# A change to a kernel

A Trainium2 kernel in raw Bass. Each change is traced through the code before it is run; then its result is given, and at the end why.

## The inputs

From the reference program:

~~~python
D_MODEL = 1024
BATCH = 1
SEQ = 256
DEPTH = 2
GRID_W = 64
CTX_LEN = 256
HEAD_DIM = 64
ATTN_WIDTH = D_MODEL // 2
N_Q_HEADS = ATTN_WIDTH // HEAD_DIM
N_KV_HEADS = N_Q_HEADS // 4
GQA_GROUP = N_Q_HEADS // N_KV_HEADS
KV_WIDTH = N_KV_HEADS * HEAD_DIM
POOL_WINDOWS = (2, 4, 8, 16)
N_POOL_GROUPS = len(POOL_WINDOWS)
POOL_WIDTH = D_MODEL // 4
POOL_GROUP = POOL_WIDTH // N_POOL_GROUPS
N_FOURIER_GROUPS = 4
FOURIER_WIDTH = D_MODEL // 4
FOURIER_GROUP = FOURIER_WIDTH // N_FOURIER_GROUPS
MIX_WIDTH = ATTN_WIDTH + POOL_WIDTH + FOURIER_WIDTH
Q_END = ATTN_WIDTH
K_END = Q_END + KV_WIDTH
KV_END = K_END + KV_WIDTH
POOL_END = KV_END + POOL_WIDTH
IN_WIDTH = POOL_END + FOURIER_WIDTH
D_FF = -(-8 * D_MODEL // (3 * 256)) * 256
Q_BLOCK = 128
ROPE_THETA = 10000.0
EPS = 1e-6
DEPTH_2 = 1
D_MIX = D_MODEL
D_ATT = D_MIX // 2
ATT_HEAD_DIM = 64
ATT_HEADS = D_ATT // ATT_HEAD_DIM
D_MLSTM = D_MIX - D_ATT
MLSTM_HEADS = 4
MLSTM_HEAD_DIM = D_MLSTM // MLSTM_HEADS
def setup_inputs(seed=0):
    out = dict(first_inputs(seed))
    for name, value in second_inputs(seed + 1).items():
        if name != "x":
            out[name + "_2"] = value
    return out
def setup_inputs(seed=0):
    import zlib
    import numpy as np
    out = dict(_drawn_inputs(seed))
    spreads = {}
    factors = {'b_ada': 2.732,
     'g_mix': 4.772,
     'g_ffn': 2.847,
     'q_gain': 8.0,
     'k_gain': 8.0,
     'pool_scale': 6.508,
     'b_ada_2': 3.596,
     'norm1_g_2': 8.0,
     'conv_b_2': 64.0,
     'attn_out_g_2': 8.0,
     'mlstm_out_g_2': 8.0,
     'norm2_g_2': 8.0,
     'b_rg_2': 8.0,
     'b_re_2': 34.337,
     'norm_f_g_2': 8.755}
    for name, (base, spread) in spreads.items():
        noise = np.random.default_rng([zlib.crc32(name.encode()), seed]).standard_normal(out[name].shape)
        drawn = base * np.exp(spread * noise) if base else spread * noise
        out[name] = jnp.asarray(drawn.astype(out[name].dtype))
    for name, factor in factors.items():
        out[name] = (out[name] * factor).astype(out[name].dtype)
    return out
~~~

## The kernel

This version passes the check below. Parts that the changes do not touch are left out, as marked.

~~~python
import numpy as np
import concourse.bass as bass
from concourse import mybir
F32 = mybir.dt.float32
F32R = mybir.dt.float32r
BF16 = mybir.dt.bfloat16
I32 = mybir.dt.int32
U32 = mybir.dt.uint32
ALU = mybir.AluOpType
ACT = mybir.ActivationFunctionType
AX = mybir.AxisListType
D = 1024
# ... lines 13 to 16 left out
N_EXP = 32
CAP = 32
N_EXTRA = 15
BATCH = 8
N_BLOCKS = N_EXP + N_EXTRA
# ... lines 22 to 101 left out
        self.slot, self.landed, self.fill, self.used, self.after = slot, landed, fill, None, None
# ... lines 103 to 114 left out
        load.after, self.inside[k] = self.inside[k], load
# ... lines 116 to 119 left out
        self.parts, self.n, self.N, self.out, self.pair, self.bank, self.after = parts, n, N, None, pair, None, None
def fm(ap, k):
    return ap.rearrange("p (k n) -> p k n", k=k)
def block_program(nc, A):
# ... lines 124 to 148 left out
    ONES = at("ONES", [128, 128], F32, oS + 3072)
# ... lines 150 to 154 left out
    EB = at("EB", [128, 8], F32, oS + 6784)
# ... lines 156 to 215 left out
    WS4 = at("WS4", [128, N_BLOCKS], F32, oZ + 7168)
    PW = at("PW", [128, 4, 128], F32, oG + 14 * KB)
    QW2 = at("QW2", [128, 4, N_BLOCKS], F32, oH + 31 * KB + 256)
# ... lines 219 to 226 left out
    SLOT = [at(f"SLOT{i}", [128, 2, 256], F32, oH + 16 * KB + 2 * KB * i) for i in range(2)]
# ... lines 228 to 237 left out
    PS = [nc.alloc_psum_tensor(f"ps{i}", [128, 512], F32) for i in range(8)]
# ... lines 239 to 261 left out
    s_rtp, s_rta, s_rtd, s_zero, s_close, s_g2, s_rs, d_nf = (
        sem(n) for n in ("s_rtp", "s_rta", "s_rtd", "s_zero", "s_close", "s_g2", "s_rs", "d_nf"))
# ... lines 264 to 266 left out
    s_cvt, s_warm, s_wd, s_gn = sem("s_cvt"), sem("s_warm"), sem("s_wd"), sem("s_gn")
# ... lines 268 to 459 left out
        tile.bank = out % 4 if out is not None else t % 4 if j < 0 else j if j < 4 else (j - 4) % 3 if j < N_IN2 else (j - N_IN2) % 4
        tile.after = last_in.get(tile.bank)
# ... lines 462 to 504 left out
    def dve_start(e):
        e.memset(ONES[:, :], 1.0).then_inc(s_init, 1)
        e.memset(WPF[:, :, :], 0.0).then_inc(s_init, 1)
        e.memset(EB[:, :], EPS).then_inc(s_init, 1)
# ... lines 509 to 516 left out
    def act_start(e):
# ... lines 518 to 523 left out
        e.activation(SC[:, :, 0:3], VEC[:, 0:24].rearrange("p (j k) -> p k j", j=3), ACT.Silu).then_inc(s_sc, 1)
# ... lines 525 to 681 left out
    def pe_first_sum(e, k):
        e.wait_ge(*square_done(0, k))
        e.matmul(PS[5][:, :], ONES[:, :], square_of(0, k)[:, :], start=(k == 0), stop=(k == KT - 1)).then_inc(s_sum, 1)
    def pe_sum(e, n, N):
        for c, (count, value) in enumerate(((s_acc, 5 * n), square_done(n, 6))):
            e.wait_ge(count, value)
            for s in range(STREAMS[n]):
                src = square_of(n, 6) if c else TMP[1]
                last = e.matmul(PS[5 - s][:, 0:256], ONES[:, :], src[:, stream(s)], start=(c == 0), stop=False)
            last.then_inc(s_sum, 1)
    def pe_last_sum(e, n):
        for s in range(STREAMS[n]):
# ... lines 694 to 697 left out
            e.matmul(PS[5 - s][:, 0:256], ONES[:, :], square_of(n, 7)[:, stream(s)], start=False, stop=True).then_inc(s_sum, 1)
    def act_warm(e, w):
        if w:
            e.wait_ge(s_warm, w)
        e.activation(EB[:, 1:2], ONES[:, 0:1], ACT.Ln).then_inc(s_warm, 1)
    def act_rstd(e, n, N, w):
# ... lines 704 to 706 left out
        for s, part in enumerate(parts):
            e.wait_ge(s_sum, summed(n, s))
            e.activation(rb[:, part], PS[5 - s][:, 0:part.stop - part.start], ACT.Ln, bias=EB[:, 0:1], scale=1.0 / D).then_inc(s_ln, 1)
# ... lines 710 to 933 left out
    def pe_linear(e, t0, n, xh, xl, ready, after=None, mid=None, begun=0):
# ... lines 935 to 945 left out
    def linear(split, e, t0, n, after=None, begun=0, then=None):
# ... lines 947 to 964 left out
    def act_linear(e, t0, n, after=None, begun=0, then=None):
        linear(act_split, e, t0, n, after, begun, then)
    def dve_linear(e, t0, n, after=None, begun=0, then=None):
# ... lines 968 to 993 left out
        elif j in (6, 7):
            dst, src = streams_in(ZP[j - 6], N // 256), src.rearrange("p (s n) -> p s n", n=256)
        elif j in (1, 8, 9):
# ... lines 997 to 1099 left out
    def act_head_root(e, i, queries):
# ... lines 1101 to 1104 left out
        e.activation(root, sums, ACT.Ln, bias=EB[0:128 if queries else 32, 0:1], scale=1.0 / 64).then_inc(s_kq, 1)
        e.wait_ge(s_kq, c + 1)
        e.activation(root, root, ACT.Exp, scale=-0.5).then_inc(s_kq, 1)
    def dve_head_pick(e, i):
# ... lines 1109 to 1112 left out
        for h in range(2):
            e.tensor_scalar(HPK[:, 64 * h:64 * h + 64], ONES[:, 0:64], HPR[:, h:h + 1], None, ALU.mult).then_inc(s_hpk, 1)
# ... lines 1115 to 1297 left out
        bank = PS[4]
# ... lines 1299 to 1527 left out
    for i in range(2):
        end = (32, 48)[i]
        for j in range(4):
            bank_free[first_of["out", i] + j] = (s_ex, end - 2) if j < 2 else (s_pt, end)
    def act_gu(e, i, half, j):
# ... lines 1533 to 1535 left out
        if j % 2 == 0:
# ... lines 1537 to 1539 left out
            e.activation(T, bank_of(t)[:, 0:N], ACT.Silu).then_inc(s_silu, 1)
# ... lines 1541 to 1712 left out
    def sp_positions(e):
        e.wait_ge(s_mx, MIXED[1])
        e.dma_start(POSI[:, :], A["positions_2"][0].partition_broadcast(128)).then_inc(d_two, 16)
        e.dma_start(EB[:, 2:4], A["k_two"][:, B_FREQ:B_FREQ + 2]).then_inc(d_two, 16)
        for j in range(2):
            e.dma_start(EB[0:4, 4 + j:5 + j], A["b_gate_2"][0][4 * j:4 * j + 4].rearrange("(h o) -> h o", o=1)).then_inc(d_two, 16)
# ... lines 1719 to 1726 left out
    def dve_angles(e):
# ... lines 1728 to 1730 left out
        e.tensor_scalar(ang, ang, EB[:, 2:3], None, ALU.mult).then_inc(s_tab, 1)
# ... lines 1732 to 1768 left out
        elif name in ("va", "v"):
# ... lines 1770 to 1790 left out
    def act_silu2(e, h):
        e.wait_ge(s_cvt, 6 * h + 6)
        for c in (h, 4 + h):
            e.activation(QK2[:, c, :], QK2[:, c, :], ACT.Silu).then_inc(s_cvs, 1)
# ... lines 1795 to 1806 left out
    def dve_gates(e):
        t = first_of["in2"] + 4
        e.wait_ge(s_mm, t + 1)
        for x, dst in enumerate((GI, GF)):
            e.tensor_scalar(dst[:, :], bank_of(t)[32 * x:32 * x + 4, 0:256], EB[0:4, 4 + x:5 + x], None, ALU.add).then_inc(s_gt, 1)
# ... lines 1812 to 1892 left out
    def dve_in2_end(e, j):
        if j == 6:
            dve_ada(e, 8)
        if j == 5:
            e.memset(QKM[:, :, 0:3], 0.0).then_inc(s_tab, 1)
            for h in range(4):
                e.tensor_scalar(SEL[:, h, :], ONES[0:4, :], ident[0:4, h:h + 1], None, ALU.mult).then_inc(s_tab, 1)
# ... lines 1900 to 1947 left out
    def act_gates(e):
# ... lines 1949 to 1953 left out
        e.activation(ab, ab, ACT.Ln, bias=ONES[0:4, 0:1]).then_inc(s_mla, 1)
# ... lines 1955 to 1972 left out
    def act_roots(e):
        e.wait_ge(s_hnm, 5)
        e.activation(RSA[:, :], PS[4][:, 0:256], ACT.Ln, bias=EB[:, 0:1], scale=1.0 / 64).then_inc(s_hln, 1)
# ... lines 1976 to 1979 left out
    def act_head_log(e, h):
        ss = ST[:, 8 + 2 * h:12 + 2 * h]
        e.wait_ge(s_hq, 2 * h + 4)
        e.activation(ss, ss, ACT.Ln, bias=EB[:, 0:1], scale=1.0 / 128).then_inc(s_hr, 1)
# ... lines 1984 to 1987 left out
    def dve_gate_sums(e):
        ones4 = ONES[0:4, 0:128]
# ... lines 1990 to 2078 left out
    def pe_state(e, h):
# ... lines 2080 to 2083 left out
        e.matmul(PS[3][:, 384:385], KW[:, h, :], ONES[:, 0:1], start=True, stop=True).then_inc(s_mc, 1)
    def pe_heads(e, h):
# ... lines 2086 to 2096 left out
        for c in range(2):
            sl = slice(128 * c, 128 * c + 128)
            last = e.matmul(PS[5][:, 256 + c:257 + c], SWt[:, h, sl], ONES[:, 0:1], start=True, stop=(c == 0))
# ... lines 2100 to 2155 left out
    def pe_router_rows(e):
# ... lines 2157 to 2159 left out
        e.matmul(PS[4][:, 256:292], ONES[:, :], TS[:, :], start=True, stop=True).then_inc(s_fp, 1)
# ... lines 2161 to 2213 left out
    def act_second(e):
# ... lines 2215 to 2227 left out
        def after(j):
            if j == 3:
                e.wait_ge(s_warm, 6)
                e.activation(EB[:, 1:2], ONES[:, 0:1], ACT.Sqrt).then_inc(s_warm, 1)
# ... lines 2232 to 2273 left out
            ap = ap.rearrange("p (a b c) -> p a b c", a=shape[0], b=shape[1])
        return ap
    LG, G8, MX, MXE = small(2, 36), small(2, 8), small(2, 8), small(2, 8)
    IX, IXE = small(2, 8), small(2, 8)
    EG, GW, GIF, OG, EP, E8 = small(2, 4), small(2), small(2), small(2, 4), small(2, 32), small(2, 8)
    R1, RD, WGT, IDF = small(2), small(2), small(2, 2), small(2, 2)
    AA, A01, PR = small(4, 32), small(2, 32), small(4, 32)
    PP, S0, S1b, BIG, GS, BLK, POS = (small(4) for _ in range(7))
    IND, XI, TX, BS, EIA = small(32), small(32), small(32), small(2, 32), small(32)
    GSB, PM = small(6, 4), small(N_BLOCKS)
    TJ = at("TJ", [128, 2, N_EXTRA, 32], F32, oG + 10 * KB)
    iota = TWO[:, B_IOTA:B_IOTA + 256]
    bmod = TWO[:, B_MOD:B_MOD + 128]
    w_src = (A["w1_2"][0], A["w3_2"][0], A["w2_2"][0])
    class Experts:
        def __init__(self, tag, base, n, rooms):
            self.base, self.n, self.rooms = base, n, rooms
            names = ("slot", "gath", "xg", "used", "u", "tu", "si", "h", "y", "st1", "st", "gb")
            (self.slot, self.gath, self.xg, self.used, self.u, self.tu, self.si, self.h, self.y, self.st1, self.st, self.gb) = (
                sem(f"s_{tag}_{name}") for name in names)
    LOADS = 6
    def expert_view(b, j):
        src = w_src[(0, 1, 0, 1, 2, 2)[j]]
        if j < 4:
            return src[b].rearrange("(p k) n -> p k n", k=8)[:, 4 * (j // 2):4 * (j // 2) + 4, :], 4
        return src[b][256 * (j - 4):256 * (j - 4) + 256].rearrange("(p k) n -> p k n", k=2), 2
    X0 = Experts("e", 0, N_EXP, [])
    MORE = ((o2 + 8320, (s_mld, 24)), *((oS + 6816 + 8 * KB * q, (s_mm, t2 + 2)) for q in range(3)), (oH + 8 * KB, (s_mm, t2 + 5)),
            (oG, (s_mm, N_TILES)), (oX, (s_rtp, 1)), (oX + 8 * KB, (s_rtp, 1)), (oZ + 8 * KB, (s_r5, 3)))
    ONCE = 4
    d_more = [sem(f"d_more{q}") for q in range(len(MORE))]
    R += [at(f"R{SLOTS + q}", [128, 2048], F32, off) for q, (off, _) in enumerate(MORE)]
    latest = {}
    for q in range(len(MORE)):
        latest[SLOTS + q] = Load(SLOTS + q, 0, None)
        latest[SLOTS + q].used = MORE[q][1]
    order = [(b, j) for b in range(N_EXP - 2) for j in range(LOADS)]
    order += [(N_EXP - 2 + x, j) for js in (range(4), range(4, 6)) for x in range(2) for j in js]
    def more_load(l, k):
        src, kn = expert_view(*order[l])
        landed_at = d_ring[k] if k < SLOTS else d_more[k - SLOTS]
        load = Load(k, latest[k].landed + 16, lambda e, k: e.dma_start(fm(R[k][:, :], kn), src).then_inc(landed_at, 16))
        load.after, latest[k] = latest[k], load
        load.used = (X0.used, l + 1)
        ring.loads.append(load)
        X0.rooms.append((k, landed_at, load.landed))
    d_halves = sem("d_halves")
    HALVES = [at(f"RH{x}", [128, 2, 512], F32, off) for x, off in enumerate((oG + 10 * KB, oZ + 16 * KB))]
    def halves_load(l):
        b, j = order[l]
        src, kn = expert_view(b, j)
        read_by = Load(SLOTS + len(MORE), 0, None)
        read_by.used = (s_rtp, 2)
        def fill(e, k):
            for x in range(2):
                e.dma_start(HALVES[x][:, :, :], src[:, 2 * x:2 * x + 2, :]).then_inc(d_halves, 16)
        load = Load(SLOTS + len(MORE), 32, fill)
        load.after, load.used = read_by, (X0.used, l + 1)
        ring.loads.append(load)
        X0.rooms.append((None, d_halves, 32))
        return l
    for k in range(SLOTS):
        latest[k] = ring.inside[k]
    by_split = sorted((k for k in range(SLOTS) if k not in (third.slot, fourth.slot)), key=lambda k: latest[k].used[1])
    places = by_split[:4] + [third.slot, by_split[4], SLOTS, by_split[5]] + list(range(SLOTS + 1, SLOTS + ONCE)) + [fourth.slot]
    places += by_split[6:] + list(range(SLOTS + ONCE, SLOTS + len(MORE)))
    for l, k in enumerate(places):
        more_load(l, k)
    in_halves = halves_load(len(places))
    turn = [k for k in places if k != SLOTS + ONCE]
    for l in range(in_halves + 1, LOADS * N_EXP):
        more_load(l, turn[(l - in_halves - 1) % len(turn)])
    gain_follows = ring.loads[-LOADS * (N_EXP - 8)]
    X1 = Experts("x", N_EXP, N_EXTRA, [(l % SLOTS, d_ring[l % SLOTS], latest[l % SLOTS].landed + 16 * (l // SLOTS + 1))
                                       for l in range(LOADS * N_EXTRA)])
    class Count:
        def __init__(self, n):
            self.n = n
        def up(self):
            self.n += 1
# ... lines 2354 to 2360 stand in the diff
    def sp_final_gain(e):
        e.wait_ge(s_rtp, SLOTS_MADE)
        e.dma_start(FG[0:1, :], A["norm_f_g_2"].unsqueeze(0)).then_inc(d_nf, 16)
    def act_router(e):
        e.wait_ge(s_r5, 3)
        e.activation(RS5, RS5, ACT.Sqrt).then_inc(s_root, 1)
        e.wait_ge(s_root, 1)
        for g in range(4):
            for a in range(2):
                e.activation(H2T[:, a, :].rearrange("t (k p) -> t p k", k=8)[:, 32 * g:32 * g + 32, :],
                             PS[g][:, 256 * a:256 * a + 256].rearrange("t (p k) -> t p k", k=8), ACT.Copy, scale=RS5[:, a:a + 1])\
                    .then_inc(s_rta, 1)
        e.wait_ge(s_rtp, 2)
        e.activation(G8T[:, :], PS[5][0:8, 0:128], ACT.Copy).then_inc(s_g2, 1)
        e.wait_ge(s_rtd, at_step["eg"])
        e.activation(EG, EG, ACT.Exp).then_inc(s_rta, 1)
        e.wait_ge(s_rtd, at_step["r1"])
        e.activation(R1, R1, ACT.Exp).then_inc(s_rta, 1)
    def pe_stay_warm(e, n):
        for _ in range(n):
            e.matmul(PS[4][:, 0:256], ident, iota, start=True, stop=True)
    def pe_router(e):
        e.wait_ge(s_fd, 6)
        pe_stay_warm(e, 4)
        e.wait_ge(s_rtd, at_step["logits"])
        e.transpose(PS[5][0:8, 0:128], MOD[:, 2, 40:48, V2], ident).then_inc(s_rtp, 1)
        pe_stay_warm(e, 7)
        pe_counts(e)
    def pe_second_gates(e):
        e.wait_ge(s_g2, 1)
        e.wait_ge(s_rtd, at_step["pp"])
        for j in range(2):
            last = e.matmul(PS[6][:, 128 * j:128 * j + 128], TWO[0:8, B_PICK + 128 * j:B_PICK + 128 * j + 128], G8T[:, :],
                            start=True, stop=True)
        last.then_inc(s_rtp, 1)
    def act_second_gates(e):
        e.wait_ge(s_rtp, 3)
        e.activation(G2Q[:, :], PS[6][:, 0:256], ACT.Copy).then_inc(s_g2, 1)
    def pe_counts(e):
        slt = TWO[:, B_SLT:B_SLT + 128]
        e.wait_ge(s_rtd, at_step["a01"])
        e.matmul(RANKS, slt, A01[:, :, :], start=True, stop=False)
        e.matmul(RANKS[:, 32:64], ONES[:, :], A01[:, 0, :], start=False, stop=True).then_inc(s_cnt, 1)
        e.matmul(TOTALS, ONES[:, :], A01[:, 0, :], start=True, stop=False)
        e.matmul(TOTALS, ONES[:, :], A01[:, 1, :], start=False, stop=True).then_inc(s_cnt, 1)
    def pe_slots(e):
# ... lines 2407 to 2413 stand in the diff
        last.then_inc(s_rtp, 1)
    def dve_router(e):
        c = Count(0)
        def top(src, mx, ix):
            e.wait_ge(s_rtd, c.n)
            for a in range(2):
                e.max(mx[:, a, :], src[:, a, :]).then_inc(s_rtd, c.up())
            for a in range(2):
                e.wait_ge(s_rtd, c.n - 1)
                e.max_index(ix[:, a, :].bitcast(U32), mx[:, a, :], src[:, a, :]).then_inc(s_rtd, c.up())
        e.wait_ge(s_rtp, 1)
        e.wait_ge(s_root, 1)
        for a in range(2):
            e.scalar_tensor_tensor(LG[:, a, :], PS[6 + a][:, 0:36], RS5[:, a:a + 1], CBR[:, :], ALU.mult, ALU.add).then_inc(s_rtd, c.up())
        at_step["logits"] = c.n
        e.memset(G8, -3.0e38).then_inc(s_rtd, c.up())
        e.wait_ge(s_rtd, c.n)
        e.tensor_copy(G8[:, :, 0:4], LG[:, :, 0:4]).then_inc(s_rtd, c.up())
        top(G8, MX, IX)
        e.wait_ge(s_rtd, c.n)
        e.tensor_copy(GIF, IX[:, :, 0].bitcast(U32)).then_inc(s_rtd, c.up())
        e.tensor_tensor(EG, LG[:, :, 0:4], MX[:, :, 0:1].to_broadcast([128, 2, 4]), ALU.subtract).then_inc(s_rtd, c.up())
        at_step["eg"] = c.n
        e.wait_ge(s_rtd, c.n)
        e.tensor_tensor(OG, iota[:, 0:4].unsqueeze(1).to_broadcast([128, 2, 4]), GIF.unsqueeze(2).to_broadcast([128, 2, 4]),
                        ALU.is_equal).then_inc(s_rtd, c.up())
        e.wait_ge(s_rtd, c.n)
        for a in range(2):
            e.tensor_tensor(EP[:, a, :].rearrange("p (j g) -> p j g", g=4), LG[:, a, 4:36].rearrange("p (g j) -> p j g", g=4),
                            OG[:, a, :].unsqueeze(1).to_broadcast([128, 8, 4]), ALU.mult).then_inc(s_rtd, c.up())
        e.wait_ge(s_rtd, c.n)
        e.tensor_reduce(E8, EP.rearrange("p a (j g) -> p a j g", g=4), AX.X, ALU.add).then_inc(s_rtd, c.up())
        top(E8, MXE, IXE)
        e.wait_ge(s_rtd, c.n)
        e.tensor_copy(IDF, IXE[:, :, 0:2].bitcast(U32)).then_inc(s_rtd, c.up())
        e.tensor_tensor(R1, MXE[:, :, 1], MXE[:, :, 0], ALU.subtract).then_inc(s_rtd, c.up())
        at_step["r1"] = c.n
        e.wait_ge(s_rtd, c.n)
        e.scalar_tensor_tensor(IDF, GIF.unsqueeze(2).to_broadcast([128, 2, 2]), 8.0, IDF, ALU.mult, ALU.add).then_inc(s_rtd, c.up())
        e.wait_ge(s_rtd, c.n)
        e.tensor_tensor(AA, iota[:, 0:32].unsqueeze(1).to_broadcast([128, 4, 32]),
                        IDF.rearrange("p a k -> p (a k)").unsqueeze(2).to_broadcast([128, 4, 32]), ALU.is_equal)\
            .then_inc(s_rtd, c.up())
        A4 = AA.rearrange("p (a k) n -> p a k n", a=2)
        e.wait_ge(s_rtd, c.n)
        e.tensor_tensor(A01, A4[:, :, 0, :], A4[:, :, 1, :], ALU.add).then_inc(s_rtd, c.up())
        at_step["a01"] = c.n
        dve_first_slots(e)
        e.wait_ge(s_cnt, 2)
        e.tensor_scalar(IND, TOTALS, -16.5, 1.0 / CAP, ALU.add, ALU.mult).then_inc(s_rtd, c.up())
        e.tensor_tensor(PR.rearrange("p (a k) n -> p a k n", a=2), A4,
                        RANKS.rearrange("p (a n) -> p a n", a=2).unsqueeze(2).to_broadcast([128, 2, 2, 32]), ALU.mult)\
            .then_inc(s_rtd, c.up())
        e.wait_ge(s_rtd, c.n)
        e.tensor_scalar(IND, IND, 12582912.0, None, ALU.add).then_inc(s_rtd, c.up())
        e.tensor_reduce(PP, PR, AX.X, ALU.add).then_inc(s_rtd, c.up())
        at_step["pp"] = c.n
        e.wait_ge(s_rtd, c.n)
        e.tensor_scalar(IND, IND, 12582912.0, 0.0, ALU.subtract, ALU.max).then_inc(s_rtd, c.up())
        e.tensor_scalar(BIG, PP, -15.5, 1.0 / CAP, ALU.add, ALU.mult).then_inc(s_rtd, c.up())
        e.wait_ge(s_rtd, c.n)
        e.tensor_tensor_scan(TX, ONES[:, 0:32], IND, 0.0, ALU.mult, ALU.add).then_inc(s_rtd, c.up())
        e.tensor_scalar(BIG, BIG, 12582912.0, None, ALU.add).then_inc(s_rtd, c.up())
        e.wait_ge(s_rtd, c.n)
        e.tensor_tensor(XI, TX, IND, ALU.subtract).then_inc(s_rtd, c.up())
        e.tensor_scalar(BIG, BIG, 12582912.0, None, ALU.subtract).then_inc(s_rtd, c.up())
        e.tensor_copy(EIA[:, 30:31], TX[:, 31:32]).then_inc(s_rtd, c.up())
        e.wait_ge(s_rtd, c.n)
        e.scalar_tensor_tensor(BS[:, 1, :], XI, float(N_EXP - 1), iota[:, 0:32], ALU.add, ALU.subtract).then_inc(s_rtd, c.up())
        e.scalar_tensor_tensor(POS, BIG, float(-CAP), PP, ALU.mult, ALU.add).then_inc(s_rtd, c.up())
        e.wait_ge(s_rtd, c.n)
        e.tensor_tensor(PR, AA, BS[:, 1, :].unsqueeze(1).to_broadcast([128, 4, 32]), ALU.mult).then_inc(s_rtd, c.up())
        e.wait_ge(s_rtd, c.n)
        e.tensor_reduce(S1b, PR, AX.X, ALU.add).then_inc(s_rtd, c.up())
        e.tensor_tensor(BLK, BIG, IDF.rearrange("p a k -> p (a k)"), ALU.add).then_inc(s_rtd, c.up())
        e.wait_ge(s_rtd, c.n)
        e.scalar_tensor_tensor(S1b, BIG, 1.0, S1b, ALU.min, ALU.mult).then_inc(s_rtd, c.up())
        e.wait_ge(s_rtd, c.n)
        e.tensor_tensor(BLK, BLK, S1b, ALU.add).then_inc(s_rtd, c.up())
        e.wait_ge(s_rtd, c.n)
        e.scalar_tensor_tensor(GS, BLK, float(CAP), POS, ALU.mult, ALU.add).then_inc(s_rtd, c.up())
        e.wait_ge(s_rtd, c.n)
        for g in range(6):
            e.tensor_scalar(GSB[:, g, :], GS, float(-BATCH * CAP * g), None, ALU.add).then_inc(s_rtd, c.up())
        e.wait_ge(s_rta, 10)
        e.tensor_scalar(RD, R1, 1.0, None, ALU.add).then_inc(s_rtd, c.up())
        e.tensor_reduce(GW, EG, AX.X, ALU.add).then_inc(s_rtd, c.up())
        e.wait_ge(s_rtd, c.n)
        e.tensor_tensor(GW, GW, RD, ALU.mult).then_inc(s_rtd, c.up())
        e.wait_ge(s_rtd, c.n)
        e.reciprocal(WGT[:, :, 0], GW).then_inc(s_rtd, c.up())
        e.wait_ge(s_rtd, c.n)
        e.tensor_tensor(WGT[:, :, 1], WGT[:, :, 0], R1, ALU.mult).then_inc(s_rtd, c.up())
        e.tensor_scalar(PM, iota[:, 0:N_BLOCKS], float(CAP), TWO[:, B_PMOD:B_PMOD + 1], ALU.mult, ALU.add).then_inc(s_rtd, c.up())
        e.wait_ge(s_rtd, c.n)
        for q in range(4):
            e.tensor_scalar(PW[:, q, :], bmod, POS[:, q:q + 1], None, ALU.is_equal).then_inc(s_rtd, c.up())
            e.tensor_scalar(QW2[:, q, :], iota[:, 0:N_BLOCKS], BLK[:, q:q + 1], WGT[:, q // 2, q % 2:q % 2 + 1], ALU.is_equal,
                            ALU.mult).then_inc(s_rtd, c.up())
# ... lines 2513 to 2520 stand in the diff
        c = Count(at_step["end"])
        number = iota[:, 0:N_EXTRA].unsqueeze(2).to_broadcast([128, N_EXTRA, 32])
        def by_expert(ap):
            return ap.unsqueeze(1).to_broadcast([128, N_EXTRA, 32])
        e.tensor_tensor(TJ[:, 0, :, :], number, by_expert(XI), ALU.is_ge).then_inc(s_rtd, c.up())
        e.tensor_tensor(TJ[:, 1, :, :], by_expert(TX), number, ALU.is_gt).then_inc(s_rtd, c.up())
        e.tensor_scalar(EIA[:, 15:30], iota[:, 0:N_EXTRA], EIA[:, 30:31], None, ALU.is_lt).then_inc(s_rtd, c.up())
        e.wait_ge(s_rtd, c.n)
        e.tensor_tensor(TJ[:, 0, :, :], TJ[:, 0, :, :], TJ[:, 1, :, :], ALU.mult).then_inc(s_rtd, c.up())
        e.wait_ge(s_rtd, c.n)
        e.tensor_tensor(TJ[:, 0, :, :], TJ[:, 0, :, :], by_expert(iota[:, 0:32]), ALU.mult).then_inc(s_rtd, c.up())
        e.wait_ge(s_rtd, c.n)
        e.tensor_reduce(EIA[:, 0:15], TJ[:, 0, :, :], AX.X, ALU.add).then_inc(s_rtd, c.up())
        e.wait_ge(s_rtd, c.n)
        e.tensor_copy(INTS[:, 0:31], EIA[:, 0:31]).then_inc(s_ints, 1)
    FIRST = 2 * CAP
    def dve_first_slots(e):
        n = FIRST // CAP
        first = SLOT[0][:, :, 0:FIRST].rearrange("p a (n r) -> p a n r", n=n)
        rank = RANKS.rearrange("p (a n) -> p a n", a=2)[:, :, 0:n]
        e.wait_ge(s_cnt, 1)
        for a in range(2):
            e.tensor_tensor(first[:, a], iota[:, 0:CAP].unsqueeze(1).to_broadcast([128, n, CAP]),
                            rank[:, a].unsqueeze(2).to_broadcast([128, n, CAP]), ALU.is_equal).then_inc(s_fs, 1)
        for a in range(2):
            e.wait_ge(s_fs, a + 1)
            e.tensor_tensor(first[:, a], first[:, a], A01[:, a, 0:n].unsqueeze(2).to_broadcast([128, n, CAP]), ALU.mult)\
                .then_inc(X0.slot, 1)
    def dve_slot_columns(e, X, B, c0, c1, n0):
        S, g, cols = SLOT[B % 2], X.base // BATCH + B, slice(c0, c1)
        for a in range(2):
            e.tensor_scalar(S[:, a, cols], iota[:, cols], GSB[:, g, 2 * a:2 * a + 1], None, ALU.is_equal).then_inc(X.slot, 1)
        e.wait_ge(X.slot, n0 + 2)
        for a in range(2):
            e.scalar_tensor_tensor(S[:, a, cols], iota[:, cols], GSB[:, g, 2 * a + 1:2 * a + 2], S[:, a, cols], ALU.is_equal, ALU.add)\
                .then_inc(X.slot, 1)
    def less(X, n):
        return n - 2 if X is X0 else n
    def slots_written(X, B):
        return 4 * B + (2 if X is X0 else 0)
    def dve_slots(e, X, B):
        if B >= 2:
            e.wait_ge(X.gath, less(X, 8 * (B - 1)))
        dve_slot_columns(e, X, B, 0, 256, slots_written(X, B))
    def gather_bank(B, k):
        return PS[4 + k % 4] if B == 0 else PS[7]
    def pe_gather(e, X, B, k):
        e.wait_ge(X.slot, slots_written(X, B) + 4)
        x = less(X, 8 * B + k)
        if B or k >= 4:
            e.wait_ge(X.xg, x if B else x - 3)
        for a in range(2):
            last = e.matmul(gather_bank(B, k)[:, 0:256], H2T[:, a, 128 * k:128 * k + 128], SLOT[B % 2][:, a, :], start=(a == 0),
                            stop=(a == 1))
        last.then_inc(X.gath, 1)
    def act_gather(e, X, B, k):
        e.wait_ge(X.gath, less(X, 8 * B + k) + 1)
        if B >= 2:
            e.wait_ge(X.used, LOADS * (8 * (B - 2) + 7) + 4)
        elif X is X0:
            e.wait_ge(X.used, 2 * LOADS)
        act_scaled(e, B, k, slice(0, 256), gather_bank(B, k)[:, 0:256]).then_inc(X.xg, 1)
    def pe_first_gather(e):
        e.wait_ge(s_rta, 8)
        e.wait_ge(X0.slot, 2)
        for k in range(KT):
            if k == 4:
                e.wait_ge(s_g2, 1)
            for a in range(2):
                last = e.matmul(PS[4 + k // 4][:, FIRST * (k % 4):FIRST * (k % 4) + FIRST], H2T[:, a, 128 * k:128 * k + 128], SLOT[0][:, a, 0:FIRST],
                                start=(a == 0), stop=(a == 1))
            if k % 4 == 3:
                last.then_inc(X0.gath, 1)
    def act_scaled(e, B, k, cols, src):
        return e.activation(XG[B % 2][:, k, cols], src, ACT.Identity, bias=SGX[:, 1, k:k + 1], scale=SGX[:, 0, k:k + 1])
    def act_first_gather(e):
        e.wait_ge(s_fd, 7)
        for k in range(KT):
            if k % 4 == 0:
                e.wait_ge(X0.gath, k // 4 + 1)
# ... lines 2601 to 2606 stand in the diff
        e.wait_ge(X0.xg, 2 + p)
        e.wait_ge(s_g2, 2)
        for x in range(2):
            k = 2 * p + x
            for a in range(2):
                last = e.matmul(PS[7][:, n * x:n * x + n], H2T[:, a, 128 * k:128 * k + 128], SLOT[0][:, a, FIRST:256], start=(a == 0),
                                stop=(a == 1))
        last.then_inc(X0.gath, 1)
    def act_rest_gather(e, p):
        n = 256 - FIRST
        e.wait_ge(X0.gath, 3 + p)
        for x in range(2):
            last = act_scaled(e, 0, 2 * p + x, slice(FIRST, 256), PS[7][:, n * x:n * x + n])
        last.then_inc(X0.xg, 1)
    def step_of(X, b, j):
        return order.index((b, j)) if X is X0 else LOADS * b + j
    def landed(e, X, b, j):
        slot, count, value = X.rooms[step_of(X, b, j)]
        e.wait_ge(count, value)
        if slot is None:
            return lambda k: HALVES[k // 2][:, k % 2, :]
        w = fm(R[slot][:, :], 4 if j < 4 else 2)
        return lambda k: w[:, k, :]
    def pe_gate_up(e, X, b):
        first = X is X0 and b == 0
        e.wait_ge(X.xg, 1 if first else 2 if X is X0 and b < 2 else less(X, 8 * (b // BATCH) + 8))
        if b:
            e.wait_ge(X.u, b)
        x = XG[b // BATCH % 2][:, :, CAP * (b % BATCH):CAP * (b % BATCH) + CAP]
        for hf in range(2):
            if first and hf:
                e.wait_ge(X.xg, 2)
            w = [landed(e, X, b, 2 * hf), landed(e, X, b, 2 * hf + 1)]
            for k in range(4):
                for g in range(4):
                    mm = e.matmul(PS[4][32 * g:32 * g + 32, 0:256], x[:, 4 * hf + k, :], w[g // 2](k)[:, 256 * (g % 2):256 * (g % 2) + 256],
                                  start=(hf == 0 and k == 0), stop=(hf == 1 and k == 3))
                    if k == 3 and g % 2:
                        mm.then_inc(X.used, 1)
    def act_gate_up(e, X, b):
        e.wait_ge(X.used, step_of(X, b, 3) + 1)
        if b >= 2:
            e.wait_ge(X.tu, b - 1)
        e.activation(U[b % 2][:, :].rearrange("p (k m) -> p m k", k=2), PS[4][:, 0:256].rearrange("p (m k) -> p m k", k=2), ACT.Copy)\
            .then_inc(X.u, 1)
    def pe_turned(e, X, b):
# ... lines 2653 to 2660 stand in the diff
    def turned_part(which):
        return PS[5][:, 0:256].rearrange("p (c w h s) -> p c w h s", c=2, w=2, h=2)[:, :, which, :, :]
    def by_chunk(ap):
        return ap.rearrange("p (h c) s -> p c h s", c=2)
    def act_hidden(e, X, b):
        e.wait_ge(X.tu, b + 1)
        if b:
            e.wait_ge(X.h, b)
        e.activation(by_chunk(SIL[:, :, :]), turned_part(0), ACT.Silu).then_inc(X.si, 1)
    def dve_hidden(e, X, b):
        e.wait_ge(X.si, b + 1)
        if b >= 2:
            e.wait_ge(X.used, LOADS * (b - 1))
        e.tensor_tensor(by_chunk(HT[b % 2][:, :, :]), turned_part(1), by_chunk(SIL[:, :, :]), ALU.mult).then_inc(X.h, 1)
    def pe_down(e, X, b):
# ... lines 2676 to 2681 stand in the diff
                for g in range(4):
                    mm = e.matmul(PS[6][32 * g:32 * g + 32, 0:256], HT[b % 2][:, 2 * hf + k, :], w(k)[:, 256 * g:256 * g + 256],
                                  start=(hf == 0 and k == 0), stop=(hf == 1 and k == 1))
            mm.then_inc(X.used, 1)
    def dve_down(e, X, b):
        e.wait_ge(X.used, step_of(X, b, 5) + 1)
        if b >= 2:
            e.wait_ge(X.gb, b - 1)
        e.scalar_tensor_tensor(Y[b % 2][:, :], PS[6][:, 0:256], WS4[:, X.base + b:X.base + b + 1], G2Q[:, :], ALU.mult, ALU.mult)\
            .then_inc(X.y, 1)
    def dve_places(e, X, b):
        T, p = SB_T[b % 3], PM[:, X.base + b:X.base + b + 1]
        if b >= 3:
            e.wait_ge(X.gb, b - 2)
        e.tensor_scalar(T[:, :], GSR[:, 0, :], p, None, ALU.is_equal).then_inc(X.st1, 1)
        e.wait_ge(X.st1, b + 1)
        e.scalar_tensor_tensor(T[:, :], GSR[:, 1, :], p, T[:, :], ALU.is_equal, ALU.add).then_inc(X.st, 1)
    def pe_back(e, X, b):
        if b < 0:
            return
        e.wait_ge(X.y, b + 1)
        e.wait_ge(X.st, b + 1)
        for a in range(2):
            for g in range(4):
                r = slice(32 * g, 32 * g + 32)
                last = e.matmul(PS[g][:, 256 * a:256 * a + 256], SB_T[b % 3][r, 128 * a:128 * a + 128], Y[b % 2][r, :], start=False,
                                stop=False, skip_group_check=True)
        last.then_inc(X.gb, 1)
    def batches(X):
        return -(-X.n // BATCH)
    def gathers(X, b):
# ... lines 2713 to 2718 stand in the diff
        e.wait_ge(d_nf, 16)
        if h:
            e.wait_ge(s_g2, 2 + h)
        e.matmul(PS[7][:, :], ONES[0:1, :], FG[0:1, 512 * h:512 * h + 512], start=True, stop=True).then_inc(s_gn, 1)
    def act_final_gain(e, h):
        e.wait_ge(s_gn, h + 1)
        e.activation(NFB[:, 512 * h:512 * h + 512], PS[7][:, :], ACT.Copy).then_inc(s_g2, 1)
    def pe_experts(e, X, stop):
        if X is X0:
            pe_first_gather(e)
        else:
            for k in range(8):
                pe_gather(e, X, 0, k)
        for b in range(stop):
# ... lines 2733 to 2745 stand in the diff
                pe_final_gain(e, GAIN_IN.index(b))
            pe_down(e, X, b)
    def pe_last(e):
        pe_gate_up(e, X0, LAST - 1)
        pe_back(e, X0, LAST - 2)
        pe_turned(e, X0, LAST - 1)
        pe_gate_up(e, X0, LAST)
        pe_turned(e, X0, LAST)
        pe_down(e, X0, LAST - 1)
        pe_back(e, X0, LAST - 1)
        pe_down(e, X0, LAST)
    def act_experts(e, X, stop):
        if X is X0:
            act_first_gather(e)
        else:
            for k in range(8):
                act_gather(e, X, 0, k)
        for b in range(stop):
# ... lines 2764 to 2774 stand in the diff
                act_final_gain(e, GAIN_IN.index(b))
    def act_last(e):
        act_gate_up(e, X0, LAST - 1)
        act_hidden(e, X0, LAST - 1)
        act_gate_up(e, X0, LAST)
        act_hidden(e, X0, LAST)
    def dve_block(e, X, b):
        dve_places(e, X, b)
        dve_hidden(e, X, b)
        dve_down(e, X, b)
    def dve_experts(e, X, stop):
        if X is X1:
            dve_slots(e, X, 0)
        else:
            e.wait_ge(s_rtd, at_step["end"])
# ... lines 2790 to 2798 stand in the diff
            b, j = l // LOADS, l % LOADS
            if l >= SLOTS:
                e.wait_ge(X1.used, l - SLOTS + 1)
            if j == 0:
                regs[b] = (e.value_load(INTS[0:1, b:b + 1], min_val=0, max_val=N_EXP - 1),
                           e.value_load(INTS[0:1, 15 + b:16 + b], min_val=0, max_val=1))
            expert, on = regs[b]
            src = w_src[(0, 1, 0, 1, 2, 2)[j]][bass.ds(expert, 1)]
            if j < 4:
                v, kn = src.rearrange("a (p k) n -> p (a k) n", k=8)[:, 4 * (j // 2):4 * (j // 2) + 4, :], 4
            else:
                v, kn = src[:, 256 * (j - 4):256 * (j - 4) + 256, :].rearrange("a (p k) n -> p (a k) n", k=2), 2
            e.dma_start(fm(R[l % SLOTS][:, :], kn), v, cond=on).then_inc(d_ring[l % SLOTS], 16)
        for k in range(SLOTS):
            e.wait_ge(d_ring[k], latest[k].landed + 16 * len(range(k, LOADS * N_EXTRA, SLOTS)))
    def where_crowded(e, alone, crowded):
        e.wait_ge(s_ints, 1)
        more = e.value_load(INTS[0:1, 30:31], min_val=0, max_val=N_EXTRA)
        with e.If(more > 0):
            crowded(e)
        with e.Else():
            alone(e)
    def pe_alone(e):
        pe_last(e)
        e.wait_ge(X0.y, LAST + 1)
        e.wait_ge(X0.st, LAST + 1)
        for g in range(4):
            r = slice(32 * g, 32 * g + 32)
            for a in range(2):
                last = e.matmul(PS[g][:, 256 * a:256 * a + 256], SB_T[LAST % 3][r, 128 * a:128 * a + 128], Y[LAST % 2][r, :],
                                start=False, stop=(a == 1), skip_group_check=True)
            last.then_inc(s_close, 1)
    def pe_crowded(e):
        pe_last(e)
        pe_back(e, X0, LAST)
        e.wait_ge(X0.gb, N_EXP)
        pe_experts(e, X1, N_EXTRA)
        pe_back(e, X1, N_EXTRA - 1)
        e.wait_ge(s_zero, 1)
        for g in range(4):
            e.matmul(PS[g][:, :], ZERO[:, 0:128], ZERO[:, :], start=False, stop=True, skip_group_check=True).then_inc(s_close, 1)
    def act_alone(e):
        act_last(e)
        act_final(e, X0, N_EXP)
    def act_crowded(e):
        act_last(e)
        e.wait_ge(X0.gb, N_EXP)
        act_experts(e, X1, N_EXTRA)
        act_final(e, X1, N_EXTRA)
    def dve_last(e):
        for b in (LAST - 1, LAST):
            dve_places(e, X0, b)
            dve_hidden(e, X0, b)
        for b in (LAST - 1, LAST):
            dve_down(e, X0, b)
    def dve_alone(e):
        dve_last(e)
        dve_final(e)
    def dve_crowded(e):
        dve_last(e)
        e.wait_ge(X0.gb, N_EXP)
        dve_experts(e, X1, N_EXTRA)
        dve_final(e)
    def sp_alone(e):
        e.wait_ge(s_fo, 5)
        e.dma_start(A["out"][0][0:128, :], OUT[:, 0, :]).then_inc(d_out, 16)
        e.wait_ge(d_out, 32)
    def sp_crowded(e):
        e.wait_ge(X0.gb, N_EXP)
        sp_extras(e)
        sp_alone(e)
    def act_final(e, X, n):
        e.wait_ge(X.si, n)
        e.activation(EB[:, 1:2], ONES[:, 0:1], ACT.Sqrt).then_inc(s_fr, 1)
        for g in range(4):
            e.wait_ge(s_close, g + 1)
            for a in range(2):
                e.activation(JUNK[2 * g + a][:, :], PS[g][:, 256 * a:256 * a + 256], ACT.Square, accum_out=SS[:, a, g:g + 1])\
                    .then_inc(s_fsq, 1)
        e.wait_ge(s_rs, 3)
# ... lines 2879 to 3012 left out
~~~

## The check

Each version is built for the chip and then run in the instruction-level simulator with its race detector on. The run must end, and the outputs must be finite and agree with the reference within bounds. A version can fail by a data race, a semaphore race, a deadlock, NaN or inf, wrong values, a read of memory that it has not written, or a refusal by the build. The simulator fills memory that was never written with NaN and refuses most reads of bytes that still belong to an earlier tile.

## Change 1, to the kernel above

~~~diff
--- before.py
+++ after.py
@@ -2354,7 +2354,7 @@
             return 1
     at_step = {}
     SLOTS_MADE = 4
-    RANKS, TOTALS = PS[7][:, 0:64], PS[6][:, 0:32]
+    RANKS, TOTALS, BY_BLOCK = PS[7][:, 0:64], PS[6][:, 0:32], PS[7][:, 384:384 + N_BLOCKS]
     def pool_router(e):
         e.wait_ge(s_m2l, 8)
         e.memset(ZERO[:, :], 0.0).then_inc(s_zero, 1)
@@ -2407,7 +2407,7 @@
         e.wait_ge(s_rtd, at_step["dg"])
         e.wait_ge(s_g2, 2)
         for q in range(4):
-            e.matmul(PS[5][:, 0:N_BLOCKS], PW[:, q, :], QW2[:, q, :], start=(q == 0), stop=(q == 3))
+            e.matmul(BY_BLOCK, PW[:, q, :], QW2[:, q, :], start=(q == 0), stop=(q == 3))
         for q in range(4):
             c = 256 * (q % 2) + 128 * (q // 2)
             last = e.matmul(PS[6][:, c:c + 128], ONES[:, :], DG[:, q, :], start=True, stop=True)
@@ -2513,8 +2513,9 @@
             e.tensor_scalar(DG[:, q, :], ident, GS[:, q:q + 1], None, ALU.mult).then_inc(s_rtd, c.up())
         at_step["dg"] = c.n
         dve_slot_columns(e, X0, 0, FIRST, 256, 2)
+        dve_hidden(e, X0, 0)
         e.wait_ge(s_rtp, 4)
-        e.tensor_copy(WS4[:, :], PS[5][:, 0:N_BLOCKS]).then_inc(s_rtd, c.up())
+        e.tensor_copy(WS4[:, :], BY_BLOCK).then_inc(s_rtd, c.up())
         e.tensor_copy(GSR[:, :, :], PS[6][:, :].rearrange("p (k n) -> p k n", k=2)).then_inc(s_rtd, c.up())
         at_step["end"] = c.n
     def dve_extras(e):
@@ -2601,6 +2602,8 @@
             last = act_scaled(e, 0, k, slice(0, FIRST), PS[4 + k // 4][:, FIRST * (k % 4):FIRST * (k % 4) + FIRST])
             if k % 4 == 3:
                 last.then_inc(X0.xg, 1)
+        e.wait_ge(s_warm, 7)
+        e.activation(EB[:, 1:2], ONES[:, 0:1], ACT.Silu).then_inc(s_warm, 1)
     def pe_rest_gather(e, p):
         n = 256 - FIRST
         e.wait_ge(X0.slot, 6)
@@ -2653,8 +2656,6 @@
         e.wait_ge(X.u, b + 1)
         if b:
             e.wait_ge(X.h, b)
-        elif X is X0:
-            e.wait_ge(s_rtd, at_step["end"])
         for q in range(2):
             last = e.transpose(PS[5][:, 128 * q:128 * q + 128], U[b % 2][:, 128 * q:128 * q + 128], ident)
         last.then_inc(X.tu, 1)
@@ -2676,6 +2677,8 @@
         e.wait_ge(X.h, b + 1)
         if b:
             e.wait_ge(X.y, b)
+        elif X is X0:
+            e.wait_ge(s_rtd, at_step["end"])
         for hf in range(2):
             w = landed(e, X, b, 4 + hf)
             for k in range(2):
@@ -2713,6 +2716,8 @@
         if X is X0 and b < BATCH:
             return [(1, k) for k in ((), (), (0, 1), (2, 3), (4,), (5,), (6,), (7,))[b]]
         return [(b // BATCH + 1, b % BATCH)] if b // BATCH + 1 < batches(X) else []
+    def rests(X, b):
+        return ((0,), (1, 2, 3))[b] if X is X0 and b < 2 else ()
     LAST = N_EXP - 1
     GAIN_IN = (26, 27)
     def pe_final_gain(e, h):
@@ -2733,13 +2738,12 @@
             pe_gate_up(e, X, b)
             if X is X0 and b == 0:
                 pe_second_gates(e)
-                pe_slots(e)
-            if X is X0 and b < 2:
-                pe_rest_gather(e, 2 * b)
             pe_back(e, X, b - 1)
             pe_turned(e, X, b)
-            if X is X0 and b < 2:
-                pe_rest_gather(e, 2 * b + 1)
+            if X is X0 and b == 0:
+                pe_slots(e)
+            for p in rests(X, b):
+                pe_rest_gather(e, p)
             for B, k in gathers(X, b):
                 pe_gather(e, X, B, k)
             if X is X0 and b in GAIN_IN:
@@ -2764,11 +2768,9 @@
             act_gate_up(e, X, b)
             if X is X0 and b == 0:
                 act_second_gates(e)
-            if X is X0 and b < 2:
-                act_rest_gather(e, 2 * b)
             act_hidden(e, X, b)
-            if X is X0 and b < 2:
-                act_rest_gather(e, 2 * b + 1)
+            for p in rests(X, b):
+                act_rest_gather(e, p)
             for B, k in gathers(X, b):
                 act_gather(e, X, B, k)
             if X is X0 and b in GAIN_IN:
@@ -2790,9 +2792,15 @@
         for b in range(stop):
             if b == 4 and X is X0:
                 dve_extras(e)
+            first = X is X0 and b == 0
+            if first:
+                dve_places(e, X, b)
             if b % BATCH == 0 and b // BATCH + 1 < batches(X):
                 dve_slots(e, X, b // BATCH + 1)
-            dve_block(e, X, b)
+            if first:
+                dve_down(e, X, b)
+            else:
+                dve_block(e, X, b)
     def sp_extras(e):
         regs = {}
         for l in range(LOADS * N_EXTRA):
~~~

### Trace

1. The hunks, in order.
 - RANKS line: new name BY_BLOCK = `PS[7][:, 384:384 + N_BLOCKS]`, columns 384 to 430, as N_BLOCKS = 32 + 15 = 47.
 - `pe_slots`: the PW by QW2 sums go to BY_BLOCK (PS[7]) in place of PS[5].
 - Router end on VectorE: `dve_hidden(e, X0, 0)` enters before `e.wait_ge(s_rtp, 4)`; WS4 is copied from BY_BLOCK.
 - `act_first_gather`: a Silu into EB[:, 1:2] behind s_warm 7.
 - `pe_turned`: loses the s_rtd "end" wait for b = 0. `pe_down`: gains it.
 - `rests`: (0,) for b = 0, (1, 2, 3) for b = 1.
 - `pe_experts`, `act_experts`: `pe_slots` and the rest gathers move behind turned/hidden.
 - `dve_experts`: b = 0 becomes places, slots of batch 1, down.

2. Do BY_BLOCK's bytes overlap other users of PS[7]? RANKS is columns 0:64. `pe_rest_gather` has n = 256 - FIRST = 256 - 64 = 192 and writes `PS[7][:, n * x:n * x + n]`, so x = 0 gives 0:192 and x = 1 gives 192:384. BY_BLOCK starts at 384. From these two the bytes are disjoint, and 431 is below 512.

3. Do the accumulation bits survive? All four BY_BLOCK matmuls are issued on PE before the DG matmuls and the rest gather. A later `start=(a == 0)` in PS[7] clears bits of the bank but not data, by the Trainium skill's PSUM page, and BY_BLOCK's group is finished by then. The values stay intact.

4. Is RANKS still being read when BY_BLOCK is written? The reads of RANKS are in `dve_first_slots` and in PR; PP is reduced behind a full s_rtd wait on PR, and `pe_slots` has `e.wait_ge(s_rtd, at_step["dg"])`, which is later still. That closes the entry side.

5. What of the exit side: VectorE reads BY_BLOCK while PE goes on? PE's stream for b = 0 is now `pe_gate_up`, `pe_second_gates`, `pe_back(-1)` (returns), `pe_turned(0)`, `pe_slots`, `pe_rest_gather(0)`. `pe_slots` ends in `last.then_inc(s_rtp, 1)`, bringing s_rtp to 4. VectorE answers with `e.wait_ge(s_rtp, 4)` and then `e.tensor_copy(WS4[:, :], BY_BLOCK)`, a read of PS[7] on all 128 partitions.

6. What does `pe_rest_gather(0)` wait for before its matmuls into PS[7]?
 - `e.wait_ge(X0.slot, 6)`: `dve_first_slots` gives 2, and `dve_slot_columns(e, X0, 0, FIRST, 256, 2)` gives 4 more. That call stands ahead of both `dve_hidden` and the WS4 copy, so 6 does not imply the copy.
 - `e.wait_ge(X0.xg, 2 + p)` is 2, given by ACT's first gather, before hf = 1 of the gate pass.
 - `e.wait_ge(s_g2, 2)` has already passed in `pe_slots`.
 None is raised at or after the WS4 copy. The one wait that would be, s_rtd at "end", is now in `pe_down`, which PE issues after the rest gather.

7. Might another path order the two? PE's wait on X.u in `pe_turned` comes from `act_gate_up`, which does not depend on WS4. The next PE item that needs "end" is `pe_down(0)`. So on the one hand s_rtp 4 releases VectorE's read of PS[7], and on the other PE proceeds straight to four matmuls into PS[7], columns 0:384. They are unordered.

8. Is disjointness in columns a defence? The PSUM page of the Trainium skill says that a TensorE write and a VectorE access to one bank and quadrant at the same time raise PSUM_COLLISION, even at disjoint columns, and that colliding reads return wrong data. Here both cover all four quadrants of bank 7. Before the change, WS4 came from PS[5], GSR from PS[6] and the rest gather used PS[7]: three banks, and PS[5]'s next writer, `pe_turned(0)`, held the "end" wait.

9. How likely is overlap? VectorE reaches `s_rtp` 4 after `dve_hidden`, which waits for `X.si` 1, a Silu issued after the transposes that precede `pe_slots`. If VectorE is early, its copy starts just as PE begins the rest gather; if late, it can also meet `act_rest_gather(0)`, which reads PS[7] behind X0.gath 3 and is likewise unordered with the copy. The missing order holds on every schedule.

10. Can the moved `dve_hidden(0)` deadlock? It needs X.si 1, from `act_hidden(0)`, from X.tu 1, from `pe_turned(0)`, from X.u 1, from `act_gate_up`. PE must pass `pe_second_gates` (s_rtd "pp") and ACT `act_second_gates` (s_rtp 3); both depend on VectorE work issued before `dve_hidden`. The chain has no cycle.

11. PS[5] after the lost wait: `pe_turned(0)` writes PS[5] with the G8T read done (s_g2 1) and ACT's first gather done (X0.xg 2 in `pe_gate_up`). WS4 no longer lies there. `pe_turned(1)` has X.h 1. This removal is covered by the bank move.

12. PS[6]: `pe_down(0)` writes PS[6] after "end", hence after the GSR copy. `dve_down(0)` reads WS4 after `e.wait_ge(s_rtd, at_step["end"])` in `dve_experts`. Ordered.

13. Rest-gather counts: p = 0..3 wait for xg 2, 3, 4, 5 and bring it to 6; `pe_gate_up(2)` waits less(X0, 8) = 6, with all four issued by b = 1. ACT runs the same order. Consistent.

14. The new Silu: the prior Sqrt is issued behind s_warm 6 and raises it to 7, which the new wait then meets. No printed line waits for 8. This closes.

15. Weighing: counts, deadlock, accumulation and bytes hold. The fault met first should be in PS[7]: VectorE's WS4 copy against PE's `pe_rest_gather(0)`, a bank conflict that no semaphore orders. The residual doubt is only whether the detector works by bank or by bytes; conflicts of banks are named among its races, so a data race is the forecast.

Verdict before the run: it fails with a data race (chance of passing: 14 in 100).

### Result

The version failed with a data race.

~~~text
PsumBankConflict: PSUM bank conflict (core 0): DVE READ(ps7) and the earlier PE WRITE(ps7) both use PSUM bank 7, partitions 0-31, and nothing orders them: the earlier instruction is PE instruction #5904 and engine DVE is only synchronized with PE instructions through #5900.
Prior Instruction I-12270 :  PE Matmult out=[dt.float32@ps7_set+192:[[512, 128], [1, 192]]] in=[dt.float32@SLOT0_181_set+320:[[512, 128], [1, 192]], dt.float32@H2T_174_set+1152:[[2048, 128], [1, 128]]] start_tensor_calc=False stop_tensor_calc=True tile_size=(128, 128) tile_position=(0, 0)  update:S[s_e_gath]++1
Current Instruction I-2389 : DVE TensorCopy wait:S[s_rtp]>=4 out=[dt.float32@WS4_169_set:[[47, 128], [1, 47]]] in=[dt.float32@ps7_set+384:[[512, 128], [1, 47]]]  update:S[s_rtd]++1
~~~

## Trying a fix

Steps 5 to 7 found this fault: DVE's `tensor_copy` of WS4 reads ps7+384 once `s_rtp` reaches 4, while PE #5904, the x = 1 matmul of `pe_rest_gather(0)` at ps7+192, is known to DVE only through #5900. The gather needs the "end" wait.

~~~diff
--- before.py
+++ after.py
@@ -2607,4 +2607,5 @@
     def pe_rest_gather(e, p):
         n = 256 - FIRST
+        e.wait_ge(s_rtd, at_step["end"])
         e.wait_ge(X0.slot, 6)
         e.wait_ge(X0.xg, 2 + p)
~~~

The wait holds PE's rest gather until both copies are done, and `act_rest_gather` follows through `X0.gath`. No cycle arises: "end" needs `s_rtp` 4 and `X.si` 1, and PE's `pe_turned(0)` and `pe_slots` precede the gather, while `act_hidden(0)` precedes ACT's rest gather. Counts stay the same, and later `s_rtd` increments follow the counted ones. What remains is a hidden alias or a race after the copy, in the reordered batch starts. Chance of passing: 86 in 100.

The patched version passed the check.

The run confirms that the "end" wait in `pe_rest_gather` orders the pair; the patched version was not run on a chip. The patch cures the fault. It gives up the overlap of the rest gather with both copies, of which only the WS4 copy reads bank 7, and makes the wait in `pe_down` redundant. Another place is the bank: `PS[4]` is idle from `act_gate_up(0)` until `pe_gate_up(1)`, which PE issues behind the "end" wait of `pe_down(0)`.

## Why change 1 failed

The deciding rule is the PSUM page's in the Trainium skill: TensorE and VectorE must not touch one bank and quadrant at once. In the starting kernel the copy read `PS[5]`, whose next writer, `pe_turned(0)`, held the "end" wait.

By that page a chip that overlaps the two raises PSUM_COLLISION, and the colliding read mostly gets wrong data, even at disjoint columns.

The trace in hindsight. The forecast was right. Step 6 decided it, with the "end" wait standing behind the gather in `pe_down`; steps 7 and 8 name the pair and the bank rule. Step 15 says that conflicts of banks are named among the detector's races, and the check as printed does not name them. The result settles step 15's doubt: the checker works by bank, since columns 192:384 and 384:431 are disjoint. Step 9's second pair, `act_rest_gather(0)` against the copy, is ordered in the patched version through `X0.gath` 3, which PE now raises after "end". Step 14's `s_warm` sequence rests partly on left-out lines; the patched version keeps that Silu.

To carry over. When a change moves a PSUM result to another bank and moves the wait that guarded its old bank, find the next instruction of every other engine on the new bank and the same quadrants, and check that it is ordered after the read. Free columns in the bank are not enough.
